# A change to a kernel

A Trainium2 kernel in raw Bass. Each change is traced through the code before it is run; then its result is given, and at the end why.

## The inputs

From the reference program:

~~~python
D_MODEL = 1024
BATCH = 1
SEQ = 512
DEPTH = 2
HEAD_DIM = 64
N_GROUP_HEADS = 4
GROUP_WIDTH = N_GROUP_HEADS * HEAD_DIM
MIX_WIDTH = 4 * GROUP_WIDTH
MLA_Q_RANK = 256
MLA_KV_RANK = 128
MLA_NOPE = 64
MLA_ROPE = 32
MLA_V = 64
SWA_KV_HEADS = 2
SWA_WINDOW = 128
IDX_HEADS = 8
IDX_DIM = 32
DSA_TOPK = 256
FOX_HEADS = 4
D_FF = 4 * D_MODEL
ROPE_THETA = 10000.0
Q_BLOCK = 128
EPS = 1e-6
IN_SPLITS = (
    MLA_Q_RANK, MLA_KV_RANK, MLA_ROPE,
    GROUP_WIDTH, SWA_KV_HEADS * HEAD_DIM, SWA_KV_HEADS * HEAD_DIM,
    GROUP_WIDTH, GROUP_WIDTH, GROUP_WIDTH, IDX_HEADS * IDX_DIM, IDX_DIM, IDX_HEADS,
    GROUP_WIDTH, GROUP_WIDTH, GROUP_WIDTH, FOX_HEADS,
)
IN_WIDTH = sum(IN_SPLITS)
DEPTH_2 = 1
DN_HEADS = 8
DN_DK = 128
DN_DV = 128
DN_QK_WIDTH = DN_HEADS * DN_DK
DN_WIDTH = DN_HEADS * DN_DV
CONV_K = 4
CHUNK = 64
DIL_CONFIGS = ((128, 1), (512, 4), (2048, 16))
HEADS_PER_GROUP = 4
ATTN_HEADS = HEADS_PER_GROUP * len(DIL_CONFIGS)
ATTN_HEAD_DIM = 64
def setup_inputs(seed=0):
    out = dict(first_inputs(seed))
    for name, value in second_inputs(seed + 1).items():
        if name != "x":
            out[name + "_2"] = value
    return out
def setup_inputs(seed=0):
    import zlib
    import numpy as np
    out = dict(_drawn_inputs(seed))
    spreads = {}
    factors = {'mla_q_norm': 8.0,
     'mla_kv_norm': 5.834,
     'swa_sinks': 8.0,
     'fox_b_f': 2.816,
     'norm_w_2': 6.739,
     'ada_b_2': 7.878,
     'a_log_2': 2.984,
     'dn_norm_w_2': 8.0,
     'final_norm_w_2': 2.79}
    for name, (base, spread) in spreads.items():
        noise = np.random.default_rng([zlib.crc32(name.encode()), seed]).standard_normal(out[name].shape)
        drawn = base * np.exp(spread * noise) if base else spread * noise
        out[name] = __import__('jax').numpy.asarray(drawn.astype(out[name].dtype))
    for name, factor in factors.items():
        out[name] = (out[name] * factor).astype(out[name].dtype)
    return out
~~~

## The kernel

This version passes the check below. Parts that the changes do not touch are left out, as marked.

~~~python
import itertools
from contextlib import ExitStack, contextmanager
import numpy as np
import concourse.bass as bass
from concourse import mybir
F32 = mybir.dt.float32
F32R = mybir.dt.float32r
BF16 = mybir.dt.bfloat16
ACT = mybir.ActivationFunctionType
ALU = mybir.AluOpType
AX_X = mybir.AxisListType.X
P = 128
S = 512
D = 1024
# ... lines 15 to 53 left out
class WeightRing:
    def __init__(self, nc, ctx):
# ... lines 56 to 59 left out
        self.split = ctx.enter_context(nc.semaphore("weights_split"))
# ... lines 61 to 109 left out
    def sems(self):
        return self.landed + [self.rounded, self.split, self.items_done]
# ... lines 112 to 116 left out
def stage(nc, names):
    with ExitStack() as ctx:
        sems = [ctx.enter_context(nc.semaphore(n)) for n in names.split()]
        yield sems
        clear(nc, sems)
class Part:
    def __init__(self, nc, ctx):
        self.nc, self.ctx, self.block, self.made = nc, ctx, None, []
    def sems(self, prefix, names):
        made = [self.ctx.enter_context(self.nc.semaphore(f"{prefix}_{n}")) for n in names.split()]
        self.made += made
        return made
# ... lines 129 to 144 left out
def spread(ap, axis, n):
    ap = ap.unsqueeze(axis)
    shape = list(ap.shape)
    shape[axis] = n
    return ap.broadcast_to(shape)
Q_NORM, KV_NORM, PER_LAYER = 0, 2, 4
def opening(part, nc, sb, psum, weights, x, operand, small, a):
    ident = sb("ident", [P, P])
# ... lines 153 to 162 left out
    conv_cols = sb("conv_cols", [P, CONV * 3 * H])
# ... lines 164 to 167 left out
    with ExitStack() as ctx:
        early = ctx.enter_context(nc.sbuf_tensor("early_root", [P, 1], F32))
        window = ctx.enter_context(nc.sbuf_tensor("window", [P, 2 * P], F32))
# ... lines 171 to 174 left out
        sems, block = part.sems("opening", TAIL_SEMS + " filled cleared masked formed gains_landed vectors_landed others_landed "
                                "vectors_turned stored halved sinks_turned x_landed_0 x_landed_1 x_landed_2 x_landed_3"), part.block
        filled, cleared, masked, formed, gains_landed, vectors_landed, others_landed, vectors_turned, stored, halved = sems[-15:-5]
# ... lines 178 to 296 left out
TAIL_SEMS = ("gain_landed tile_done summed gated squared totalled rooted renormed squared_again rooted_again scaled turned "
             "high_rows low_rows tail_own")
class Norm:
    def __init__(self, psum, x, weights, ident, eps, small, work, operand, sems, again=None, ident_half=None):
        self.ident_half = ident_half
        self.SLOTS, self.TURNS = work.shape[1] - 1, 2
        self.psum, self.x, self.weights, self.ident, self.eps = psum, x, weights, ident, eps
        self.rows, self.gain, self.operand = work[:, 0:self.SLOTS, :], work[:, self.SLOTS, :], operand
# ... lines 305 to 366 left out
    def bank(self, t, b):
# ... lines 368 to 403 left out
        psum, weights = self.psum, self.weights
# ... lines 405 to 411 left out
        psum, weights = self.psum, self.weights
# ... lines 413 to 442 left out
    def add(self, dve, c, t, end, gate=None):
# ... lines 444 to 465 left out
        weights, end = self.weights, start + 2 * per_half
# ... lines 467 to 488 left out
        weights, end = self.weights, start + 2 * per_half
# ... lines 490 to 511 left out
def attention(block, psum, jobs, stores, ident, ident_half, probs, probs_t, stats, sems, besides=None, ready={},
              freed=None, turns_ready=(), values_ready=(), held=None, fill=None):
    (scored, found, shifted, powered, inverted, normed, turned, copied_act, copied_dve, valued, stored, stored_low,
     dve_own, besides_done, sink_shifted, sink_powered) = sems
# ... lines 516 to 524 left out
    def _(pe):
        def scores(p):
            pair = (2 * p, 2 * p + 1)
# ... lines 528 to 554 left out
        def values(p):
# ... lines 556 to 558 left out
            pair = (2 * p, 2 * p + 1)
# ... lines 560 to 594 left out
        own = Chain(dve, dve_own)
# ... lines 596 to 714 left out
ATTENTION_SEMS = ("scored found shifted powered inverted normed turned copied_act copied_dve valued stored stored_low "
                  "dve_own besides_done sink_shifted sink_powered")
def product_by_tokens(pe, psum, bank, weights, lhs, n_items, chunks, written=None, k=0):
# ... lines 718 to 729 left out
def product_by_channels(pe, psum, banks, weights, pair, chunks, written=None, ready=(), between=None):
# ... lines 731 to 736 left out
        for h, bank in enumerate(banks):
# ... lines 738 to 756 left out
class OutputProducts:
# ... lines 758 to 760 left out
        self.per_half, self.weights, self.lhs, self.psum, self.x = per_half, weights, lhs, psum, x
        self.block, self.ident, self.gain, self.scaled_rows, self.junk = part.block, ident, gain, scaled, junk
        self.operand = operand
# ... lines 764 to 792 left out
    def bank(self, c, t):
# ... lines 794 to 805 left out
        weights, k = self.weights, 0
# ... lines 807 to 837 left out
        out, high = (self.operand[:, 4 * c:4 * c + 4, j, t * P:(t + 1) * P] for j in (1, 0))
# ... lines 839 to 861 left out
        start, per_half, weights = self.start, self.per_half, self.weights
# ... lines 863 to 928 left out
def layers(nc, psum, x, operand, weights, consts, vectors, plans, small, besides_last, a, first, opened, begin):
    ident, ones, causal, (ident_half, causal_half, window), gate_forms, eps = consts
    all_gains, all_sinks, all_forget_bias = vectors
    table_rows = nc.inline_tensor(tables(), name="position_tables")
    for l, (_, n_out, n_down) in enumerate(plans):
        lay = ExitStack()
        def sb(name, shape, ctx=lay, dtype=F32):
            return ctx.enter_context(nc.sbuf_tensor(f"{name}_{l}", shape, dtype))
# ... lines 937 to 940 left out
        with opened if l == 0 else ExitStack() as whole:
            layer = first if l == 0 else whole.enter_context(part(nc))
            with ExitStack() as mix:
# ... lines 944 to 963 left out
                with ExitStack() as ctx:
                    jobs = layer_jobs(turned, values, gates, kept, causal_half, window, sinks)
                    n_jobs = len(jobs)
                    stores = [(pair[:, 0, :], lambda bank: bank, pair[:, 1, :]) for pair in lhs]
                    sems = layer.sems(f"mix_{l}", ATTENTION_SEMS)
                    scored, powered, stored_low = sems[0], sems[3], sems[11]
# ... lines 970 to 975 left out
                              sb("stats", [P, 5, n_jobs], ctx), sems,
# ... lines 977 to 1031 left out
    def __init__(self, psum, weights, turned_x, hidden, n, work, start, sems, summed=None):
        self.summed = summed
        self.psum, self.weights, self.turned_x, self.hidden, self.n, self.start = psum, weights, turned_x, hidden, n, start
        flat = work[:].rearrange("p r d -> p (r d)").rearrange("p (b s) -> p b s", s=S)
        self.relu, self.square = flat[:, 0:self.B], flat[:, self.B:2 * self.B]
        self.rectified, self.squared, self.rounded, self.low = sems
# ... lines 1038 to 1049 left out
        weights, B = self.weights, self.B
# ... lines 1051 to 1079 left out
def mlp(part, prefix, output, psum, x, weights, operand, hidden, n, work, per_half, ident, ident_half, eps, small, gain_row,
# ... lines 1081 to 1089 left out
    sems, block, input_ready = part.sems(prefix, names), part.block, (output.low_rows, 2 * T)
    rectified_1, squared_1, high_1, low_1, summed_1, masked = sems[n_tail:n_tail + 6]
    rectified, squares_done, high, low, biases_landed, rows_ready, columns_ready, bias_own = sems[-8:]
# ... lines 1093 to 1237 left out
def front(part, prefix, psum, weights, operand, turned, values, lat, gates, chosen, gains, forget_bias, gate_forms, small, ident, ident_half, causal,
# ... lines 1239 to 1268 left out
    sems, block, held = part.sems(prefix, names), part.block, {}
# ... lines 1270 to 1499 left out
        own = Chain(dve, dve_own)
# ... lines 1501 to 1597 left out
    def _(pool):
        own = Chain(pool, pool_own)
# ... lines 1600 to 1614 left out
        pool.wait_ge(squared, 2 * T)
        pool.tensor_copy(spread_f.rearrange("p t (h c) -> p t h c", h=4),
                         spread(lat[:, :, LATENT_W - 4:LATENT_W], 3, 32)).then_inc(repeated, 1)
# ... lines 1618 to 1644 left out
def layer_jobs(turned, values, gates, chosen, causal, window, sinks):
    jobs = []
    for group in JOB_ORDER:
        for pair in range(2):
# ... lines 1649 to 1687 left out
H = 8
CONV = 4
# ... lines 1690 to 1692 left out
GROUPS = 3
DILATION = (1, 4, 16)
def second_masks(decay_mask, level_masks, window_incl_half, residues_half, window_incl, residues):
    def build(pool, own):
# ... lines 1697 to 1711 left out
        keep(window_incl[:], [[-1, 2 * P]], P, 1, MASKED)
        keep(residues[:], [[-1, P]], 0, 1, MASKED)
        keep(residues[:].rearrange("p (j w) -> p j w", w=32), [[32, 4], [0, 32]], 31, -1, MASKED)
# ... lines 1715 to 1721 stand in the diff
    exps, lasts, restart, split = scratch
    sums, inverse_square, root = (scratch_cols for scratch_cols in tok_cols[1])
    cols = tok_cols[0]
# ... lines 1725 to 1729 left out
    tiles = [k_t[:, h, :] for h in range(H)] + [q_t[:, h, :] for h in range(H)] + [v_t[:, h, :] for h in range(H)]
    filters = list(range(H, 2 * H)) + list(range(H)) + list(range(2 * H, 3 * H))
    def tokens(dst, h):
        return dst[:, :, h * P:(h + 1) * P]
# ... lines 1734 to 1743 stand in the diff
            sp.dma_start(x_kept[:], x[:]).then_inc(x_stored, 16)
            weights.send(sp, end)
            sp.wait_ge(x_stored, 16)
        @block.tensor
        def _(pe):
            w = weights.take(pe)
            for k in range(KD):
                mm = product(pe, psum[0:2 * H, ROWS, :], [w[j][:, k, :] for j in (0, 1)],
                             [turned_x[:, k, j, :] for j in (0, 1)], start=(k == 0), stop=(k == KD - 1))
            weights.used(mm)
            def turn(c):
# ... lines 1755 to 1762 left out
                if c // H == 1:
                    pe.wait_ge(squared, c + 1)
# ... lines 1765 to 1771 left out
            def turn_rows():
                pe.wait_ge(decays_ready, 3)
                pe.wait_ge(beta_ready, 1)
# ... lines 1775 to 1785 left out
                mm.then_inc(rows_turned, 1)
# ... lines 1787 to 1795 left out
            for j in range(N - LAG, N):
                turn(j)
                keep_busy(pe, psum[:, 0, :], ident_half, 24)
                if j == N - LAG + 1:
                    pe.wait_ge(beta_scaled, 1)
                    pe.transpose(psum[0:T * H, ROWS, 0:P], cols[:, 0].rearrange("p t h -> p (t h)"), ident[:]
                                 ).then_inc(beta_turned, 1)
        @block.scalar
        def _(act):
            def evict(c):
# ... lines 1806 to 1808 left out
                act.activation(tokens(k_tok if c < H else v_tok, c % H), by_token(psum[:, TB[c % len(TB)], :]),
                               ACT.Copy).then_inc(evicted, 1)
            def gates(c):
# ... lines 1812 to 1815 left out
                if c == 1:
                    act.wait_ge(rows_read, 2)
                    act.activation(soft[:, 1, :], soft[:, 1, :], ACT.Ln).then_inc(rows_log, 1)
# ... lines 1819 to 1824 stand in the diff
                    act.wait_ge(inverse_ready, 1)
                    act.activation(root, inverse_square[:, 0], ACT.Sqrt).then_inc(root_ready, 1)
                    act.activation(cols[:, 6].rearrange("p t h -> p (t h)"), inverse_square[:, 1], ACT.Sqrt,
# ... lines 1828 to 1833 stand in the diff
                    gates(c)
                    if c % 2 == 0:
                        act.wait_ge(weights.items_done, start + c + 2)
                    if c >= 3:
                        act.wait_ge(activated, c - 2)
                    act.activation(before[:, c % 3, 3:3 + S], psum[:, c % NB, :], ACT.Copy).then_inc(copied, 1)
# ... lines 1840 to 1847 left out
        def _(dve):
            own = Chain(dve, row_own)
            col_own = Chain(dve, cols_own)
            def part(ap, a):
                return ap.rearrange("p (n a c) -> p n a c", a=2, c=half)[:, :, a, :]
            def gates(c):
# ... lines 1854 to 1865 left out
                if c == 2:
                    dve.wait_ge(rows_log, 1)
# ... lines 1868 to 1879 left out
                    dve.tensor_tensor(lasts[:, 2 * T:3 * T], first, second, ALU.add).then_inc(lasts_ready, 1)
                    dve.tensor_tensor(exps[:, 1, :].rearrange("p (n c) -> p n c", c=CH), spread(second, 2, CH),
                                      split.rearrange("p (n c) -> p n c", c=CH), ALU.subtract).then_inc(lasts_ready, 1)
                if c == LAG + 2:
                    dve.wait_ge(rows_turned, 1)
# ... lines 1885 to 1889 left out
                if c == 2 * H + REDUCE:
                    dve.wait_ge(reduced, 2 * H)
                    col_own(dve.tensor_scalar(sums, sums, EPS, None, ALU.add))
                    dve.reciprocal(inverse_square, sums).then_inc(inverse_ready, 1)
                if c == 2 * H + REDUCE + 2:
                    dve.wait_ge(root_ready, 2)
# ... lines 1896 to 1898 left out
                    dve.tensor_tensor(cols[:, 2], cols[:, 2], cols[:, 0], ALU.mult).then_inc(beta_scaled, 1)
            def reduce(c):
# ... lines 1901 to 1905 left out
                else:
                    dve.wait_ge(squared, c + 1)
                    src = squares[c % NSQ]
                dve.tensor_reduce(out, by_token(src), AX_X, ALU.add).then_inc(reduced, 1)
            dve.memset(before[:, :, 0:3], 0.0).then_inc(zeroed, 1)
            weights.low(dve, start - 1)
            own_taps = Chain(dve, zeroed)
            own_taps.n = 1
            for c in range(N):
# ... lines 1915 to 1919 left out
                own_taps(dve.tensor_scalar(acc, b[:, 0:S], conv_cols[:, f:f + 1], None, ALU.mult))
                for j in (1, 2):
                    own_taps(dve.scalar_tensor_tensor(out=acc, in0=b[:, j:j + S], scalar=conv_cols[:, 24 * j + f:24 * j + f + 1],
                                                      in1=acc, op0=ALU.mult, op1=ALU.add))
                dve.scalar_tensor_tensor(out=b[:, 3:3 + S], in0=b[:, 3:3 + S], scalar=conv_cols[:, 72 + f:73 + f], in1=acc,
                                         op0=ALU.mult, op1=ALU.add).then_inc(convolved, 1)
                if REDUCE <= c < REDUCE + 2 * H:
                    reduce(c - REDUCE)
            dve.wait_ge(beta_turned, 1)
# ... lines 1929 to 1936 stand in the diff
                else:
                    pool.wait_ge(activated, c + 1)
                    src = by_token(tiles[c])
# ... lines 1940 to 1943 left out
                pool.tensor_tensor(by_token(squares[c % NSQ]), src, src, ALU.mult).then_inc(squared, 1)
# ... lines 1945 to 1958 left out
def delta_order():
# ... lines 1960 to 1963 left out
    order += "base base dense base dense".split() * 10 + "dense dense base turn back".split() + ["dense"] * 10
    unit = "level scan dense level dense scan level dense dense level dense level dense reload".split()
    late = "level scan dense level dense scan level dense level dense level dense reload".split()
# ... lines 1967 to 1973 stand in the diff
    decs, vb, inverse_t = (y, lms[1]), eg, blocks
    G, HG = 2, 4
    N = T * G
    NH = H
# ... lines 1978 to 1984 left out
    def column(hh):
        return slice(hh * P, (hh + 1) * P)
# ... lines 1987 to 1990 left out
    def attn(i):
        t, g = i // G, i % G
        return k_t[:, HG * g:HG * (g + 1), t * P:(t + 1) * P]
# ... lines 1994 to 1997 left out
    with stage(nc, "beta_out beta_in formed argued decayed exp_ready lower_ready attn_ready q_decayed blocks_out "
# ... lines 1999 to 2008 left out
        def _(sp):
            def out():
                for t in range(T):
                    if t == 0:
                        for c in range(T):
                            sp.dma_start(beta_rows[NB * c:NB * (c + 1)].rearrange("b h i -> h b i"),
                                         beta_t[c * NH:(c + 1) * NH].rearrange("h (b i) -> h b i", b=NB)).then_inc(beta_out, 16)
                    sp.wait_ge(lower_ready, G * (t + 1))
                    for b in range(NB):
                        sp.dma_start(block_rows[NB * t + b].rearrange("h j i -> j h i"),
                                     diagonal(lt[:, t * NH * P:(t + 1) * NH * P], b)).then_inc(blocks_out, 16)
# ... lines 2020 to 2053 left out
            def spill(c):
                sp.wait_ge(evicted, c + 1)
                sp.dma_start(spilled[c], staging[:, c % SLOTS, :]).then_inc(spilled_slot[c % SLOTS], 16)
# ... lines 2057 to 2071 left out
        def _(pe):
            def form():
                for i in range(N):
                    t, g = i // G, i % G
                    tile = slice(t * P, (t + 1) * P)
                    bank = 3 * (i % 2)
                    if i >= 2:
                        pe.wait_ge(attn_ready, i - 1)
# ... lines 2080 to 2086 stand in the diff
                        pe.matmul(psum[:, bank + 1, column(hh)], k_t[:, h, tile], k_t[:, h, tile], start=True, stop=True)
                        mm = pe.matmul(psum[:, bank + 2, column(hh)], k_t[:, h, tile], q_t[:, h, tile], start=True, stop=True)
                    mm.then_inc(formed, 1)
                    yield
            def level():
                for i in range(N):
                    t, g = i // G, i % G
                    at = NH * P // G * g
                    for lv in range(2):
                        j = 2 * i + lv
                        pe.wait_ge(level_ready, j + 1)
                        if lv == 0:
# ... lines 2099 to 2102 left out
                            else:
                                pe.wait_ge(stored, i)
# ... lines 2105 to 2131 left out
            def scan():
                def read(i):
                    t, g = i // G, i % G
                    tile = slice(t * P, (t + 1) * P)
                    pe.wait_ge(stored, i + 1)
# ... lines 2137 to 2146 left out
                def products_of(i):
# ... lines 2148 to 2150 left out
                    else:
                        pe.wait_ge(stored, i + 1)
# ... lines 2153 to 2194 left out
        def _(act):
            def form():
                for i in range(N):
                    t, g = i // G, i % G
                    bank, dec = 3 * (i % 2), decs[i % 2]
# ... lines 2200 to 2210 left out
            def turn():
                act.wait_ge(inverted, 1)
                act.activation(matrix(inverse_t), matrix(inverse).rearrange("p r c -> p c r"), ACT.Copy).then_inc(inverse_turned, 1)
# ... lines 2214 to 2261 left out
        def _(dve):
# ... lines 2263 to 2265 left out
            def form():
                for i in range(N):
                    t, g = i // G, i % G
                    bank, dec = 3 * (i % 2), decs[i % 2]
# ... lines 2270 to 2319 left out
            def scan():
                for i in range(N):
                    t, g = i // G, i % G
                    c = slice(HG * P * g, HG * P * (g + 1))
                    if t:
                        dve.wait_ge(read_state, i - 1)
                        dve.tensor_tensor(v_tok[:, t, c], v_tok[:, t, c], psum[:, READ, :], ALU.subtract).then_inc(u_ready, 1)
# ... lines 2327 to 2348 left out
        def _(pool):
            def decay_queries(i):
# ... lines 2351 to 2354 left out
                pool.tensor_tensor(q_t[:, hs, tile], q_t[:, hs, tile], heads(eg), ALU.mult).then_inc(q_decayed, 1)
            def operands(i):
# ... lines 2357 to 2374 left out
                pool.tensor_tensor(heads(slot(i)), kk, spread(tok_cols[:, 2, t, hs], 2, P), ALU.mult).then_inc(k_ready, 1)
                pool.wait_ge(k_ready, i + 1)
                pool.tensor_tensor(kk, kk, spread(tok_cols[:, 3, t, hs], 2, P), ALU.mult).then_inc(k_decayed, 1)
# ... lines 2378 to 2381 left out
def row_gate_products(part, psum, weights, pair, pair_ready, merged, gate_ready, bank_free):
    start = weights.taken
    end = start + KD
    times_done, = part.sems("rows", "times_done")
# ... lines 2386 to 2415 left out
def second_items(w_in, w_proj_a, w_proj_b, w_out):
    one = lambda w: w.rearrange("o r c -> (o r) c")
    win, wa, wb, wout = (one(w) for w in (w_in, w_proj_a, w_proj_b, w_out))
    KB = wb.shape[0] // P
# ... lines 2420 to 2426 left out
    return items + out_items, n_conv, len(out_items), KB
def second_part(nc, psum, x, turned_x, weights, consts, vectors, masks, plan, small, out, a):
    ident, ones, causal, (ident_half, causal_half, window), gate_forms, eps = consts
    cols, conv_cols, head_vecs, gate_row, silu_c = vectors
    decay_mask, level_masks, window_incl_half, residues_half = masks
    _, n_conv, n_out, KB = plan
    n_conv += weights.taken
    with ExitStack() as all2:
        def sb(name, shape, ctx=all2, dtype=F32):
            return ctx.enter_context(nc.sbuf_tensor(name, shape, dtype))
        qk = sb("qk", [P, 2 * H, S])
        v_tok = sb("v_tok", [P, T, D])
        x_kept = nc.dram_tensor("x_kept", [P, T, D], F32, kind="Internal")
        spilled = nc.dram_tensor("spilled", [2 * H + KB, P, S], F32, kind="Internal")
        q_t, k_t = qk[:, 0:H, :], qk[:, H:2 * H, :]
        scratch = v_tok[:].rearrange("p t d -> p (t d)").rearrange("p (k s) -> p k s", k=H)
        with ExitStack() as conv:
            decay_rows = sb("decay_rows", [H, S], conv)
# ... lines 2445 to 2456 stand in the diff
                                      x[:, 3, :].rearrange("p (i s) -> p i s", i=2)) for i in range(2)],
                                     sb("soft", [H, 2, S], c2), sb("sigmoids", [2 * H, S], c2)[:],
                                     (x[0:H, 0, :].rearrange("p (a s) -> p a s", a=2), x[0:H, 2, 0:4 * T], x[0:H, 1, 0:S],
                                      x[0:H, 1, S:2 * S])), n_conv, (x, x_kept))
                flat_x, flat_v = (b[:].rearrange("p a c -> p (a c)") for b in (x, v_t))
                work = (flat_x, sb("inverse_rows", [P, D], ctx)[:],
                        sb("inverse_cols", [P, D], ctx)[:], flat_v[:, 2560:3072], flat_v[:, 3072:3584],
                        (flat_v[:, 3584:4096], sb("lower_64", [P, 512], ctx)[:]),
# ... lines 2465 to 2471 stand in the diff
                          ("inverse_out", [BLOCKS, H, SIZE, SIZE]), ("inverse_t_out", [BLOCKS, H, SIZE, SIZE]))), 2 * H + KB)
        merged = scratch
        with ExitStack() as ctx:
            y_pair = sb("y_pair", [P, KD, 2, S], ctx, F32R)
            q = sb("q_dilated", [P, KB, S], ctx)
            stats = sb("stats_2", [P, 5, 2 * GROUPS * 2 * T], ctx)
            y = x[:].rearrange("p t d -> p (t d)").rearrange("p (c s) -> p c s", s=S)[:, 0:KB, :]
            k = k_t[:, 0:KB, :]
            v = q_t.rearrange("p c s -> p (c s)")[:, 0:T * KB * P].rearrange("p (t c) -> p t c", t=T)
            with part(nc) as merge:
                stored, v_stored, low, gate_ready = projected_and_gated(
                    merge, psum, weights, turned_x, v_tok, q_t, y_pair, merged, k_t.rearrange("p c s -> p (c s)"), spilled, cols,
# ... lines 2484 to 2496 stand in the diff
                    n_out // 2, a["final_norm_w_2"].rearrange("(o d) -> o d", o=1), gate_row, qk[:, 0:2, :], out)
PROJECT_ORDER = ("dense dense gated dense gated dense gated dense gated dense gated dense gated dense gated dense gated dense gated "
                 "dense gated dense dense dense dense dense gated dense dense dense").split()
def projected_and_gated(part, psum, weights, operand, o_tok, z, y_pair, gate_a, junk, spilled, cols, ident, o_stats, v_t, q, k, v, C):
    base = weights.taken
    pairs = 3 * C // 2
    N_STATS = T * H
    order = PROJECT_ORDER
    found = [(dst[:, c, :], c // 2) for dst in (v_t, q, k) for c in range(C)]
    def by_head(ap):
        return ap.rearrange("p (h c) -> p h c", h=H)
    (z_landed, gate_landed, stored, o_squared, o_mean, o_root, o_own, o_scaled, z_ready, turned, gated, high, low, v_turned,
     v_stored, gate_ready) = part.sems("heads", "z_landed gate_landed stored o_squared o_mean o_root o_own o_scaled z_ready "
# ... lines 2510 to 2512 left out
    def _(sp):
        sp.dma_start(z, spilled[0:H].rearrange("c p s -> p c s")).then_inc(z_landed, 16)
        def dense():
            for d in range(2 * pairs):
                weights.send(sp, base + d + 1)
                if d == 12:
                    sp.wait_ge(turned, H)
                    sp.dma_start(gate_a, spilled[H:2 * H].rearrange("c p s -> p c s")).then_inc(gate_landed, 16)
# ... lines 2521 to 2523 left out
    def _(pe):
        def dense():
            for p in range(pairs):
                if p >= 2:
                    pe.wait_ge(stored, 2 * (p - 1))
# ... lines 2529 to 2537 left out
        def gated_steps():
# ... lines 2539 to 2552 left out
            pe.wait_ge(stored, C)
# ... lines 2554 to 2565 left out
    def _(act):
        def dense():
            for p in range(pairs):
                for i in range(2):
                    weights.high(act, base + 2 * p + i)
                    if i:
# ... lines 2572 to 2574 left out
                        for h in range(2):
                            dst, g = found[2 * p + h]
                            act.activation(in_order(dst, g), permuted(psum[:, 2 * (p % 2) + h, :], g),
                                           ACT.Copy).then_inc(stored, 1)
                    yield
        def gated_steps():
# ... lines 2581 to 2590 left out
            act.wait_ge(z_landed, 16)
            for h in range(H):
                act.activation(z[:, h, :], z[:, h, :], ACT.Silu).then_inc(z_ready, 1)
            yield
            for half in range(2):
                yield
                for h in range(4 * half, 4 * half + 4):
                    act.wait_ge(gated, h + 1)
                    act.activation(y_pair[:, h, 0, :], z[:, h, :], ACT.Copy).then_inc(high, 1)
                yield
            act.wait_ge(low, H)
            for c in range(C):
# ... lines 2603 to 2605 left out
                act.activation(v[:, :, c * P:(c + 1) * P], psum[:, 4 + c % 4, :].rearrange("p (t c) -> p t c", t=T),
                               ACT.Copy).then_inc(v_stored, 1)
# ... lines 2608 to 2614 left out
    def _(dve):
        own = Chain(dve, o_own)
# ... lines 2617 to 2620 left out
        def gated_steps():
# ... lines 2622 to 2628 left out
            for t in range(T):
                o = by_head(o_tok[:, t, :])
                dve.tensor_tensor(o, o, spread(o_stats[:, 3, t * H:(t + 1) * H], 2, P), ALU.mult).then_inc(o_scaled, 1)
            yield
            for half in range(2):
                for h in range(4 * half, 4 * half + 4):
                    dve.wait_ge(turned, h + 1)
                    dve.wait_ge(z_ready, h + 1)
# ... lines 2637 to 2639 left out
                for h in range(4 * half, 4 * half + 4):
                    dve.wait_ge(high, h + 1)
                    dve.tensor_tensor(y_pair[:, h, 1, :], z[:, h, :], y_pair[:, h, 0, :].bitcast(F32),
                                      ALU.subtract).then_inc(low, 1)
                yield
        woven(order, dense=dense(), gated=gated_steps())
    return stored, v_stored, low, gate_ready
def dilated_attention(part, ready, freed, psum, q, k, v, y, stats, C, window_incl, causal, residues, ident, ident_half, sb):
    jobs = []
    for g in range(GROUPS):
        for pair in range(2):
            for b, i in itertools.product(range(T), (2 * pair, 2 * pair + 1)):
                c = 2 * g + i // 2
                r = 64 * (i % 2)
                blocks = [b] if g else list(range(max(b - 1, 0), b + 1))
                w = len(blocks) * P
                keys = slice(blocks[0] * P, (b + 1) * P)
                mask = (window_incl[:, 2 * P - w:2 * P], causal[:], residues[:])[g]
                jobs.append(Job([(q[r:r + 64, c, b * P:(b + 1) * P], k[r:r + 64, c, keys])], w, mask, 64 ** -0.5,
                                [v[:, kb, c * P + r:c * P + r + 64] for kb in blocks]))
    stores = [(permuted(y[:, c, :], c // 2), lambda bank, g=c // 2: in_order(bank, g), None)
              for c in range(C)]
    sems = part.sems("dilated", ATTENTION_SEMS)
# ... lines 2663 to 2676 stand in the diff
    def _(sp):
        sp.wait_ge(*scores_done)
        sp.dma_start(z, spilled_z.rearrange("c p s -> p c s")).then_inc(z_landed, 16)
        weights.send(sp, base + KD)
        sp.wait_ge(z_landed, 16)
    @block.tensor
    def _(pe):
        def dense():
            for p in range(KD // 2):
                if p == 0:
                    pe.wait_ge(*powers_done)
                if p >= 2:
                    pe.wait_ge(stored, 2 * (p - 1))
# ... lines 2690 to 2698 left out
        def merge():
            yield
            pe.wait_ge(dve_own, 1)
            for g in range(GROUPS):
                for b in range(T):
                    src = stats[:, 3, 16 * g + b:16 * g + b + 13:4]
# ... lines 2705 to 2710 left out
                        out = out[:, 4 * b:4 * b + 4, :]
                    mm = pe.transpose(out, src, ident[:])
            mm.then_inc(turned, 1)
# ... lines 2714 to 2726 stand in the diff
    @block.scalar
    def _(act):
        def dense():
            for p in range(KD // 2):
                for i in range(2):
                    weights.high(act, base + 2 * p + i)
                    if i:
                        act.wait_ge(weights.items_done, base + 2 * p + 2)
                        for h in range(2):
                            act.activation(gate_b[:, 2 * p + h, :], psum[:, 2 * (p % 2) + h, :],
                                           ACT.Sigmoid).then_inc(stored, 1)
                    yield
        def merge():
            act.activation(stats[:, 2, :], stats[:, 1, :], ACT.Ln).then_inc(logged, 1)
            act.wait_ge(z_landed, 16)
            for c in range(C):
# ... lines 2743 to 2752 stand in the diff
                act.wait_ge(weighed, c + 1)
                act.activation(y_pair[:, c, 0, :], y[:, c, :], ACT.Copy).then_inc(high, 1)
            yield
        woven(order, dense=dense(), merge=merge())
    @block.vector
    def _(dve):
        own = Chain(dve, dve_own)
# ... lines 2760 to 2763 left out
        def merge():
            dve.wait_ge(logged, 1)
            by_head = [stats[:, i, :].rearrange("p (a b c) -> p a b c", b=T, c=2) for i in (2, 0)]
# ... lines 2767 to 2774 stand in the diff
                own(dve.tensor_copy(lse[:, g, :], psum[0:4, 4 + g, :]))
            own(dve.tensor_tensor(top[:, 0, :], lse[:, 0, :], lse[:, 1, :], ALU.max))
            own(dve.tensor_tensor(top[:, 0, :], top[:, 0, :], lse[:, 2, :], ALU.max))
            for g in range(GROUPS):
                own(dve.tensor_tensor(lse[:, g, :], lse[:, g, :], top[:, 0, :], ALU.subtract))
            yield
            yield
            dve.wait_ge(powered, 1)
            own(dve.tensor_tensor(top[:, 0, :], lse[:, 0, :], lse[:, 1, :], ALU.add))
            own(dve.tensor_tensor(top[:, 0, :], top[:, 0, :], lse[:, 2, :], ALU.add))
            own(dve.reciprocal(top[:, 1, :], top[:, 0, :]))
            for g in range(GROUPS):
# ... lines 2787 to 2792 stand in the diff
                                  ALU.subtract).then_inc(low, 1)
            for c in range(C):
                if c == 3:
                    yield
                dve.wait_ge(spread_done, c + 1)
                dve.wait_ge(weighted, c + 1)
                dve.tensor_tensor(y[:, c, :], y[:, c, :], psum[:, 4 + c % 4, :], ALU.mult).then_inc(weighed, 1)
                if c:
                    rest(c - 1)
            rest(C - 1)
            yield
# ... lines 2804 to 2809 stand in the diff
    return stored, weighed, low, weighted
def merged_and_last_products(part, gate_stored, banks_weighed, y_low, z_weighted, psum, weights, y_pair, C, gate_b, merged, operand, x, x_kept, ident, eps, small, work, per_half,
                             gain_row, gate_row, products, out):
    start = weights.taken
    last = start + KD
    sems = part.sems("last", TAIL_SEMS + " x_landed gate_taken merged_done high low out_landed")
    block = part.block
    x_landed, gate_taken, merged_done, high, low, out_landed = sems[-6:]
    tail = Residual(psum, x, weights, ident, eps, small, work, None, sems[:-6])
    @block.sync
    def _(sp):
        weights.send(sp, start + 1)
        sp.wait_ge(y_low, C)
        sp.dma_start(x[:], x_kept[:]).then_inc(x_landed, 16)
        weights.send(sp, last)
        sp.wait_ge(z_weighted, C)
# ... lines 2826 to 2832 left out
    def _(pe):
        for c in range(0, KD, 2):
            if c < 4:
                pe.wait_ge(gate_stored, 6 + c)
            else:
                pe.wait_ge(banks_weighed, C)
# ... lines 2839 to 2841 left out
    def _(act):
        def round_merged(c):
            act.wait_ge(merged_done, c + 1)
            act.activation(operand[:, c, 0, :], merged[:, c, :], ACT.Copy).then_inc(high, 1)
# ... lines 2846 to 2853 left out
    def _(dve):
        def rest(c):
            dve.wait_ge(high, c + 1)
            dve.tensor_tensor(operand[:, c, 1, :], merged[:, c, :], operand[:, c, 0, :].bitcast(F32),
                              ALU.subtract).then_inc(low, 1)
        for c in range(KD):
            weights.low(dve, start + c)
            dve.wait_ge(weights.items_done, start + 2 * (c // 2) + 2)
            dve.tensor_tensor(gate_b[:, c, :], psum[:, c, :], gate_b[:, c, :], ALU.mult).then_inc(gate_taken, 1)
            dve.wait_ge(gate_taken, c + 1)
            dve.tensor_tensor(merged[:, c, :], merged[:, c, :], gate_b[:, c, :], ALU.add).then_inc(merged_done, 1)
# ... lines 2865 to 2870 left out
def program(nc, a, out):
    with ExitStack() as ctx:
        def sb(name, shape, dtype=F32, ctx=ctx):
            return ctx.enter_context(nc.sbuf_tensor(name, shape, dtype))
        psum = ctx.enter_context(nc.psum_tensor("psum", [P, 8, 512], F32))
        x = sb("x_stream", [P, T, D])
        weights = WeightRing(nc, ctx)
# ... lines 2878 to 2880 left out
        weights.restart([i for plan in plans for i in plan[0]] + plan_2[0])
        operand = sb("operand", [P, KD, 2, S], F32R)
# ... lines 2883 to 2918 left out
~~~

## The check

Each version is built for the chip and then run in the instruction-level simulator with its race detector on. The run must end, and the outputs must be finite and agree with the reference within bounds. A version can fail by a data race, a semaphore race, a deadlock, NaN or inf, wrong values, a read of memory that it has not written, or a refusal by the build. The simulator fills memory that was never written with NaN and refuses most reads of bytes that still belong to an earlier tile. The race detector takes semaphore waits and drains, with what follows from them, as order. Queue order serves between TensorE's matmuls and transposes, except in the row-tile case below; on another engine it does not order a compute instruction's write after an earlier compute instruction's read, whatever the distance. It also counts as data races, when nothing orders them, two engines on one PSUM bank and 32-partition quadrant, reads included; two matmuls from different row tiles of one tiling mode into one bank and quadrant; and two Pool instructions in which different Q7 cores both read or both write the same 16 partitions, the cores being counted from each operand's start partition. A wait on an engine's compute instruction covers its earlier compute instructions. Most reads of SBUF or PSUM bytes last written under another tensor's name are refused, padding included.

## Change 1, to the kernel above

~~~diff
--- before.py
+++ after.py
@@ -1715,7 +1715,7 @@
         own(pool.tensor_copy(window_incl_half[:], window_incl[:]))
         own(pool.tensor_copy(residues_half[:], residues[:]))
     return build
-def convolved_heads(nc, psum, weights, turned_x, q_t, k_t, v_t, k_tok, v_tok, decay, beta_t, tok_cols, last_decay, conv_cols,
+def convolved_heads(nc, psum, weights, turned_x, q_t, k_t, v_t, k_tok, v_tok, decay, decay_pair, pick_head, beta_t, tok_cols, last_decay, conv_cols,
                     head_vecs, ident, ident_half, work, end, keep):
     before, sums_of_taps, squares, soft, sigmoids, scratch = work
     x, x_kept = keep
@@ -1734,10 +1734,10 @@
     def by_token(bank):
         return bank.rearrange("p (t c) -> p t c", t=T)
     with stage(nc, "x_stored zeroed copied convolved activated turned evicted squared reduced row_own rows_read rows_exp rows_log "
-                   "beta_ready lasts_ready decays_ready rows_turned cols_own inverse_ready root_ready beta_scaled beta_turned "
+                   "beta_ready lasts_ready decays_ready decay_high decay_low rows_turned cols_own inverse_ready root_ready beta_scaled beta_turned "
                    "beta_copied") as (
             x_stored, zeroed, copied, convolved, activated, turned, evicted, squared, reduced, row_own, rows_read, rows_exp,
-            rows_log, beta_ready, lasts_ready, decays_ready, rows_turned, cols_own, inverse_ready, root_ready, beta_scaled,
+            rows_log, beta_ready, lasts_ready, decays_ready, decay_high, decay_low, rows_turned, cols_own, inverse_ready, root_ready, beta_scaled,
             beta_turned, beta_copied), nc.Block() as block:
         @block.sync
         def _(sp):
@@ -1819,6 +1819,7 @@
                     act.activation(sigmoids, psum[0:2 * H, ROWS, :], ACT.Sigmoid).then_inc(beta_ready, 1)
                 if c == 3:
                     act.wait_ge(lasts_ready, 2)
+                    act.activation(decay_pair[0:H], decay, ACT.Copy).then_inc(decay_high, 1)
                     for ap in (exps[:, 0, :], exps[:, 1, :], lasts[:, 2 * T:3 * T]):
                         act.activation(ap, ap, ACT.Exp).then_inc(decays_ready, 1)
                 if c == 2 * H + REDUCE + 1:
@@ -1828,6 +1829,7 @@
                                    scale=1.0 / P).then_inc(root_ready, 1)
             weights.high(act, start - 1)
             act.wait_ge(zeroed, 1)
+            act.wait_ge(decay_low, 1)
             for c in range(N + 1):
                 if c < N:
                     weights.high(act, start + c + 1)
@@ -1929,8 +1931,14 @@
             dve.tensor_copy(beta_t, psum[0:T * H, ROWS, 0:P]).then_inc(beta_copied, 1)
         @block.gpsimd
         def _(pool):
+            pool.memset(decay_pair.bitcast(F32), 0.0).then_inc(decay_low, 1)
+            pool.tensor_tensor(pick_head, ident[0:32 + H, 0:H], ident[0:32 + H, 32:32 + H], ALU.add).then_inc(decay_low, 1)
             pool.wait_ge(x_stored, 16)
             for c in range(2 * H):
+                if c == 2:
+                    pool.wait_ge(decay_high, 1)
+                    pool.tensor_tensor(decay_pair[32:32 + H], decay, decay_pair[0:H].bitcast(F32),
+                                       ALU.subtract).then_inc(decay_low, 1)
                 if c < H:
                     pool.wait_ge(evicted, c + 1)
                     src = tokens(k_tok, c)
@@ -1967,7 +1975,7 @@
     for i in range(G_UNITS):
         order += [step for step in (unit if i < G_UNITS - 5 else late) if step != "scan" or i]
     return order + ["scan", "scan"]
-def delta(nc, psum, weights, turned_x, spilled, staging, q_t, k_t, k_tok, v_tok, decay_rows, beta_t, tok_cols, last_decay,
+def delta(nc, psum, weights, turned_x, spilled, staging, q_t, k_t, k_tok, v_tok, decay_pair, pick_head, beta_t, tok_cols, last_decay,
           decay_mask, level_masks, ident, work, scratch, n_dense):
     lt, x_m, x_t, y, eg, lms, state, blocks, inverse, outer, beta = work
     beta_rows, block_rows, inverse_out, inverse_t_out = scratch
@@ -2080,7 +2088,7 @@
                         pe.wait_ge(exp_ready, i - 1)
                     for hh in range(HG):
                         h = HG * g + hh
-                        pe.matmul(psum[:, bank, column(hh)], ident[0:NH, h:h + 1].broadcast_to([NH, P]), decay_rows[:, tile],
+                        pe.matmul(psum[:, bank, column(hh)], pick_head[:, h:h + 1].broadcast_to([32 + NH, P]), decay_pair[:, tile],
                                   start=True, stop=True)
                     for hh in range(HG):
                         h = HG * g + hh
@@ -2445,12 +2453,14 @@
             beta_t = sb("beta_turned_rows", [T * H, P], conv)
             tok_cols = sb("tok_cols", [P, 7, T, H], conv)
             last_decay = sb("last_decay", [P, H, 2 * T], conv)
+            rounded_decay = sb("rounded_decay", [32 + H, S + H], conv, F32R)
+            decay_pair, pick_head = rounded_decay[:, 0:S], rounded_decay[:, S:S + H]
             with ExitStack() as ctx:
                 v_t = sb("v_t", [P, H, S], ctx)
                 k_tok = sb("k_tok", [P, T, D], ctx)
                 with ExitStack() as c2:
                     sums = sb("head_sums", [P, 5, T * H], c2)
-                    convolved_heads(nc, psum, weights, turned_x, q_t, k_t, v_t, k_tok, v_tok, decay_rows[:], beta_t[:],
+                    convolved_heads(nc, psum, weights, turned_x, q_t, k_t, v_t, k_tok, v_tok, decay_rows[:], decay_pair, pick_head, beta_t[:],
                                     (tok_cols, (sums[:, 0:2], sums[:, 2:4], sums[:, 4])), last_decay, conv_cols, head_vecs, ident,
                                     ident_half,
                                     (sb("before", [P, 3, S + 3], c2), sb("tap_sums", [P, 2, S], c2), [b[:, i, :] for b in (sb("squares", [P, 2, S], c2),
@@ -2465,7 +2475,7 @@
                         flat_v[:, 1536:2560].rearrange("p (h c) -> p h c", h=H),
                         sb("blocks", [P, SIZE * SIZE], ctx)[:], sb("block_inverse", [P, SIZE * SIZE], ctx)[:],
                         sb("outer", [P, 256], ctx)[:], sb("block_beta", [P, SIZE], ctx)[:])
-                delta(nc, psum, weights, turned_x, spilled, v_t[:, 0:3, :], q_t, k_t, k_tok, v_tok, decay_rows, beta_t, tok_cols,
+                delta(nc, psum, weights, turned_x, spilled, v_t[:, 0:3, :], q_t, k_t, k_tok, v_tok, decay_pair, pick_head, beta_t, tok_cols,
                       last_decay, decay_mask, level_masks, ident, work,
                       tuple(nc.dram_tensor(name, shape, F32, kind="Internal") for name, shape in (
                           ("beta_rows", [BLOCKS, H, SIZE]), ("block_rows", [BLOCKS, H, SIZE, SIZE]),
@@ -2484,13 +2494,14 @@
                     ident, sb("o_stats", [P, 4, T * H], ctx), y, q, k, v, KB)
                 times_done = row_gate_products(merge, psum, weights, y_pair, (low, H), merged, gate_ready,
                                                ((v_stored, KB), (v_stored, KB), (stored, 3 * KB), (stored, 3 * KB)))
-                scores_done, powers_done = dilated_attention(
+                scores_done, powers_done, scores_turned = dilated_attention(
                     merge, {0: ((stored, 3 * KB), (v_stored, KB))}, (times_done, (KD - 2, KD)), psum, q, k, v, y, stats, KB,
                     window_incl_half, causal_half, residues_half, ident, ident_half, sb)
                 with ExitStack() as c2:
                     gate_stored, banks_weighed, y_low, z_weighted = gate_and_merge_weights(
-                        merge, scores_done, powers_done, psum, weights, turned_x, q_t, k, spilled[2 * H:2 * H + KB], y, y_pair,
-                        stats, sb("lse", [4, GROUPS, S], c2), sb("top", [4, 2, S], c2), sb("pair", [4, 2, P], c2), ident, KB)
+                        merge, scores_done, powers_done, scores_turned, psum, weights, turned_x, q_t, k, spilled[2 * H:2 * H + KB], y, y_pair,
+                        stats, q[0:4, 0:GROUPS, :], q[0:4, GROUPS:GROUPS + 2, :], sb("lse_pair", [36, GROUPS, S], c2, F32R)[:],
+                        sb("pair", [36, 2, P], c2, F32R)[:], ident, KB)
                 merged_and_last_products(
                     merge, gate_stored, banks_weighed, y_low, z_weighted, psum, weights, y_pair, KB, q_t, merged, turned_x, x,
                     x_kept, ident, eps, small, qk[:].rearrange("p n s -> p (n s)")[:, D:6 * D].rearrange("p (r d) -> p r d", d=D),
@@ -2663,14 +2674,14 @@
     with ExitStack() as c2:
         attention(part.block, psum, jobs, stores, ident, ident_half, sb("probs2", [P, 8, 2 * P], c2),
                   sb("probs_t2", [P, 4, 2 * P], c2), stats, sems, None, ready, freed)
-    scored, powered = sems[0], sems[3]
-    return (scored, len(jobs)), (powered, len(jobs))
+    scored, powered, turned = sems[0], sems[3], sems[6]
+    return (scored, len(jobs)), (powered, len(jobs)), (turned, len(jobs))
 GATE_ORDER = "dense merge dense merge dense merge dense merge dense merge dense merge dense merge dense".split()
-def gate_and_merge_weights(part, scores_done, powers_done, psum, weights, operand, gate_b, z, spilled_z, y, y_pair, stats, lse, top, pair, ident, C):
+def gate_and_merge_weights(part, scores_done, powers_done, scores_turned, psum, weights, operand, gate_b, z, spilled_z, y, y_pair, stats, lse, top, lse_pair, pair, ident, C):
     base = weights.taken
     order = GATE_ORDER
-    (z_landed, stored, logged, z_ready, weighted, turned, dve_own, summed_lse, powered, spread_done, weighed, high,
-     low) = part.sems("merge", "z_landed stored logged z_ready weighted turned dve_own summed_lse powered spread_done "
+    (z_landed, stored, logged, z_ready, weighted, turned, dve_own, summed_lse, lse_high, zeroed, powered, spread_done, weighed, high,
+     low) = part.sems("merge", "z_landed stored logged z_ready weighted turned dve_own summed_lse lse_high zeroed powered spread_done "
                       "weighed high low")
     block = part.block
     @block.sync
@@ -2714,13 +2725,13 @@
             yield
             yield
             yield
-            pe.wait_ge(summed_lse, 1)
+            pe.wait_ge(summed_lse, 2)
             for c in range(C):
                 if c == 3:
                     yield
                 if c >= 4:
                     pe.wait_ge(weighed, c - 3)
-                pe.matmul(psum[:, 4 + c % 4, :], pair[:, c % 2, :], lse[:, c // 2, :], start=True, stop=True
+                pe.matmul(psum[:, 4 + c % 4, :], pair[:, c % 2, :], lse_pair[:, c // 2, :], start=True, stop=True
                           ).then_inc(spread_done, 1)
             yield
         woven(order, dense=dense(), merge=merge())
@@ -2743,10 +2754,13 @@
                 act.activation(z[:, c, :], z[:, c, :], ACT.Silu).then_inc(z_ready, 1)
             yield
             yield
-            act.wait_ge(dve_own, 3 + GROUPS + 2 + GROUPS)
+            act.wait_ge(dve_own, 5 + GROUPS + 2 + GROUPS)
             act.activation(lse[:], lse[:], ACT.Exp).then_inc(powered, 1)
             yield
             yield
+            act.wait_ge(summed_lse, 1)
+            act.wait_ge(zeroed, 2)
+            act.activation(lse_pair[0:4], lse[:], ACT.Copy).then_inc(lse_high, 1)
             for c in range(C):
                 if c == 3:
                     yield
@@ -2767,8 +2781,10 @@
             own(dve.tensor_tensor(stats[:, 3, :].rearrange("p (a c b) -> p a b c", b=T, c=2), by_head[0], by_head[1],
                                   ALU.subtract))
             for j in range(2):
-                own(dve.tensor_copy(pair[:, j, :].rearrange("p (a c) -> p a c", a=2),
-                                    spread(ident[0:4, 2 * j:2 * j + 2], 2, 64)))
+                dve.wait_ge(zeroed, 1)
+                for r in (0, 32):
+                    own(dve.tensor_copy(pair[r:r + 4, j, :].rearrange("p (a c) -> p a c", a=2),
+                                        spread(ident[r:r + 4, r + 2 * j:r + 2 * j + 2], 2, 64)))
             yield
             dve.wait_ge(turned, 1)
             for g in range(GROUPS):
@@ -2787,6 +2803,8 @@
                 product_done = dve.tensor_tensor(lse[:, g, :], lse[:, g, :], top[:, 1, :], ALU.mult)
             product_done.then_inc(summed_lse, 1)
             yield
+            dve.wait_ge(lse_high, 1)
+            dve.tensor_tensor(lse_pair[32:36], lse[:], lse_pair[0:4].bitcast(F32), ALU.subtract).then_inc(summed_lse, 1)
             def rest(c):
                 dve.wait_ge(high, c + 1)
                 dve.tensor_tensor(y_pair[:, c, 1, :], y[:, c, :], y_pair[:, c, 0, :].bitcast(F32),
@@ -2804,6 +2822,9 @@
         woven(order, dense=dense(), merge=merge())
     @block.gpsimd
     def _(pool):
+        pool.wait_ge(*scores_turned)
+        pool.memset(pair.bitcast(F32), 0.0).then_inc(zeroed, 1)
+        pool.memset(lse_pair.bitcast(F32), 0.0).then_inc(zeroed, 1)
         for c in range(C):
             pool.wait_ge(z_ready, c + 1)
             pool.tensor_tensor(y[:, c, :], y[:, c, :], z[:, c, :], ALU.mult).then_inc(weighted, 1)
~~~

### Trace

1. The hunks, in order.
- `convolved_heads` takes `decay_pair` and `pick_head`, and gets semaphores `decay_high` and `decay_low`.
- ScalarE at gate `c == 3` copies `decay` into `decay_pair[0:H]` and increments `decay_high`. It also waits `decay_low >= 1` before its loop.
- Pool memsets `decay_pair` through `.bitcast(F32)`, writes `pick_head`, and at `c == 2` writes `decay_pair[32:32 + H]`. Each increments `decay_low`.
- The `form` matmul in `delta` uses `pick_head` and `decay_pair` with 40 rows.
- New tensor `rounded_decay`, `[40, 520]`, F32R.
- `lse` and `top` move into `q[0:4, ...]`. `lse_pair` `[36, 3, 512]` and `pair` `[36, 2, 128]` are F32R.
- `dilated_attention` also returns `turned` (`sems[6]`).
- The merge gets `lse_high` and `zeroed`, and TensorE waits `summed_lse >= 2`.
- ScalarE waits `dve_own` at 5+3+2+3 and copies `lse` into `lse_pair[0:4]`.
- VectorE writes `pair` at rows 0 and 32, and writes `lse_pair[32:36]`.
- Pool waits `scores_turned`, then zeroes `pair` and `lse_pair`.

2. Are the semaphore names unpacked in step? The two new names stand after `decays_ready` in both string and tuple, and after `summed_lse` in both for the merge. In `ATTENTION_SEMS`, index 6 is `turned`. Consistent.

3. Can different increments meet `act.wait_ge(decay_low, 1)`? Pool raises `decay_low` to 1 (memset), 2 (`pick_head`) and 3 (low half). All come from one engine, so value 1 is the memset, which orders ScalarE's write of `decay_pair[0:8]` after it. Pool's `c == 2` write of rows 32-39 waits `decay_high`, which follows that same ScalarE wait, so the memset precedes it by transitivity. `pick_head` occupies columns 512-519, disjoint from the memset's 0-511.

4. Is `decay` final when ScalarE copies it? The copy follows `act.wait_ge(lasts_ready, 2)`. The second `lasts_ready` increment is VectorE's last instruction of its gate `c == 2`, and a wait covers that engine's earlier instructions. The lines that write `decay` are left out.

5. Does the Pool wait at `c == 2` close a cycle? ScalarE's gate 3 needs `lasts_ready`, from VectorE's gate 2, which needs `rows_log` from ScalarE's gate 1. `squared` is awaited by TensorE only for `c // H == 1`, and by VectorE's `reduce(c - REDUCE)`. Pool has produced `squared` 1 and 2 before it blocks. No printed wait makes gate 3 depend on `squared >= 3`.

6. Are the input partitions of `pick_head`'s add legal? Both inputs are `ident[0:40, ...]`, starting at partition 0, as does the output. Column h gets a one at row h and at row 32+h, so the matmul sums the high and low halves over rows that are otherwise zero. The arithmetic is right.

7. Pool's neighbours in `convolved_heads`. The check counts two Pool instructions whose different Q7 cores both read or both write the same 16 partitions, with cores counted from each operand's start.
- The memset and the `pick_head` add both start at partition 0, so the same cores serve the same partitions.
- The `c == 2` subtract writes partitions 32-39 with core 0, since its output starts at 32. It reads partitions 0-7 with core 0.
- The `pick_head` add wrote partitions 32-39 with core 2. It precedes square 0 and square 1 on the queue.
- The square at `c = 1` writes `squares[1]` over 128 partitions, so core 2 writes partitions 32-47. It is the instruction directly in front of the subtract.

8. Is anything ordering the subtract after those writes? Its only wait is `pool.wait_ge(decay_high, 1)`. Behind `decay_high` stand `decay_low >= 1`, which is the memset only, and `lasts_ready >= 2`. Neither involves `squared` or `decay_low >= 2` in the printed lines. The Trainium skill, "GPSIMD Engine Reference", says consecutive Pool instructions are no barrier between cores. So core 0 writing partitions 32-39 is unordered against core 2 writing partitions 32-39 in the `pick_head` add and partitions 32-47 in squares 0 and 1, and against square 2 after it, whose printed wait is `evicted >= 3`. Lines 1940-1943 are left out. As the check words it, the rule goes by the 16-partition group, so this meets the definition of a data race.

9. Are the new F32R writes legal? ScalarE Copy, Pool `tensor_tensor` and VectorE write under the F32R dtype, as `y_pair` does. The memsets, though, write the F32R tensors as F32 through `bitcast`, and those bytes are then read by an F32R matmul. Whether the build accepts an unrounded producer, or a Pool F32R output, the Trainium skill does not say. This stays open.

10. Operand partitions. The subtracts take both inputs from partition 0 (`decay` with `decay_pair[0:H]`, `lse` with `lse_pair[0:4]`), which meets the equal-start rule in the Trainium skill, "VectorE: DVE Perf Modes". The outputs start at 32, a quadrant boundary. The matmuls have 40 and 36 contraction rows from partition 0.

11. The `dve_own` count. One subtract, then four `pair` copies make 5, previously 1+2 = 3. Three `lse` copies, two maxima and three subtracts follow, giving 13, which matches `5 + GROUPS + 2 + GROUPS`. TensorE's `dve_own >= 1` is still the `stats` subtract.

12. Is `q` free for `lse` and `top`? `KB` is 6 here (`C` groups `c // 2` over 3), so slices 0:3 and 3:5 fit. The first write follows `dve.wait_ge(turned, 1)`, a TensorE instruction issued after all score matmuls that read `q`, and that wait covers them. The bytes stay under the name `q_dilated`.

13. `pair` and `lse_pair` reuse the freed `probs2` space. `scores_turned` covers TensorE's transposes that read `probs`. `lse_pair` is 6144 bytes per partition and `pair` 1024, together 7168. `probs2` is 8×256×4 = 8192 bytes if `sb` keeps its F32 default, so the new tensors stay inside `probs2` and clear `probs_t2`, assuming stack order. Both are fully memset under their own names before any read.

14. Merge ordering. `zeroed >= 1` guards the `pair` copies and `zeroed >= 2` guards ScalarE's copy. VectorE's write of rows 32-35 waits `lse_high`, so it follows the memset. `summed_lse >= 2` covers both halves and `pair` for TensorE. In `GATE_ORDER`, ScalarE's copy needs `summed_lse >= 1`, issued in VectorE's previous step, and precedes its `weighed` waits. No cycle appears. The Pool memsets there all start at partition 0.

15. Weighing. The merge part closes throughout. A build refusal over F32R producers is possible and would come first, but nothing printed establishes it. The Pool subtract into `decay_pair[32:32 + H]` has core 0 writing a partition group that core 2 writes in neighbouring Pool instructions, with no printed wait between them. The forecast is a data race reported in `convolved_heads`.

Verdict before the run: it fails with a data race (chance of passing: 33 in 100).

### Result

The version failed with a data race.

~~~text
RaceCondition: Serialization hazard (Pool instruction with Q7 core 2 writing SBUF partitions 32-47 then Pool instruction with Q7 core 0 writing SBUF partitions 32-47): the earlier instruction is Pool instruction #233 and engine Pool is only synchronized with Pool instructions through #230 when the current instruction issues; two Q7 cores both reading, or both writing, the same 16 SBUF partitions at the same time can corrupt data and hang the Pool engine (seen on trn2 hardware). Make the Pool engine wait for the earlier instruction's completion before it issues the current one.
Earlier instruction:
I-14799 :  PL TensorTensor wait:S[evicted]>=2 out=[dt.float32@squares_set+512:[[1024, 128], [1, 512]]] in=[dt.float32@k_tok_set+128:[[4096, 128], [1024, 4], [1, 128]], dt.float32@k_tok_set+128:[[4096, 128], [1024, 4], [1, 128]]] op=AluOpType.mult  update:S[squared]++1
Current instruction:
I-14801 :  PL TensorTensor wait:S[decay_high]>=1 out=[dt.float32r@rounded_decay_set+16640:[[520, 8], [1, 512]]] in=[dt.float32@decay_rows_set:[[512, 8], [1, 512]], dt.float32@rounded_decay_set:[[520, 8], [1, 512]]] op=AluOpType.subtract  update:S[decay_low]++1
~~~

## Trying a fix

Steps 7 and 8 found it. Instruction #233 is the c = 1 square, core 2 on partitions 32-47. The current subtract uses core 0 there; Pool is synchronized only through #230. Waits are needed before the subtract and, for square 2, after it.

~~~diff
--- before.py
+++ after.py
@@ -1938,6 +1938,8 @@
                 if c == 2:
                     pool.wait_ge(decay_high, 1)
+                    pool.wait_ge(squared, 2)
                     pool.tensor_tensor(decay_pair[32:32 + H], decay, decay_pair[0:H].bitcast(F32),
                                        ALU.subtract).then_inc(decay_low, 1)
+                    pool.wait_ge(decay_low, 3)
                 if c < H:
                     pool.wait_ge(evicted, c + 1)
~~~

The wait for squared at 2 covers square 1 and Pool's earlier instructions, the pick_head add included. The wait for decay_low at 3 completes the subtract before square 2. Both counts come from Pool instructions already issued, so no cycle arises, provided that no left-out line increments squared. The remaining risk is a fault in the untested merge part, such as the count of scores_turned or the reuse of probs2; the trace's account of it makes a pass likely. Chance of passing: 84 in 100.

The patched version passed the check.

The run confirms that the two waits, tried together and not on a chip, remove the race and that no other fault follows in the check. They are real completion waits, so the patch cures the fault. It gives up overlap between Pool's cores around the subtract and keeps the whole change. Neither wait was tested alone, and no other printed place needs mending.

## Why change 1 failed

The deciding rule is the check's own: Q7 cores are counted from each operand's start partition, and two different cores may not both read or both write one 16-partition group unless a wait or an explicit drain orders the later instruction after the earlier one's completion. Before the change, the printed squares all started at partition 0, so each group kept its core.

The message states that such overlap can corrupt data and hang the Pool engine, as seen on trn2.

The trace in hindsight. Steps 7 and 8 decided it, and they hold. The open doubt of step 9 is settled for the build: the F32 memsets and the Pool F32R output were accepted, and the patched version keeps them. The hazards that step 8 named against the `pick_head` add and square 2 are closed by the two added waits. Steps 4, 5 and 8 rested partly on left-out lines; step 12 inferred `KB` as 6, and step 13 assumed an F32 `probs2` and stack order.

To carry over. When a change adds a Pool instruction, or moves an operand's start partition, count the Q7 cores from each operand's start and compare them with those of the Pool instructions before and after it. Where different cores both write or both read one 16-partition group, look for a wait, direct or through other engines, or an explicit drain, that orders the later instruction after the earlier one's completion.
